# A change to a kernel

A Trainium2 kernel in raw Bass. Each change is traced through the code before it is run; then its result is given, and at the end why.

## The inputs

From the reference program:

~~~python
D_MODEL = 1024
BATCH = 1
SEQ = 512
DEPTH = 2
CHUNK = 64
N_META = 16
N_MIXERS = 2
D_FF = 4 * D_MODEL
EPS = 1e-6
M_HEADS = 8
M_DQK = D_MODEL // (2 * M_HEADS)
M_DV = D_MODEL // M_HEADS
M_QK = M_HEADS * M_DQK
M_V = M_HEADS * M_DV
M_IN = 2 * M_QK + 2 * M_V + 2 * M_HEADS
M_CHUNK = 64
A_HEADS = 8
A_DH = D_MODEL // (2 * A_HEADS)
A_DV = 2 * A_DH
Q_BLOCK = 128
SUBLN_EPS = 1e-5
N_MLSTM = (DEPTH + 1) // 2
N_DIFF = DEPTH // 2
kernel_name = "hybrid_mlstm_diffattn_stream_encoder"
_drawn_inputs = setup_inputs
def setup_inputs(seed: int = 0) -> dict:
    key = jax.random.key(seed)
    ks = jax.random.split(key, 16)
    nrm = jax.random.normal
    f32 = jnp.float32
    x = nrm(ks[0], (BATCH, SEQ, D_MODEL), f32)
    meta_tokens = nrm(ks[1], (N_META, D_MODEL), f32)
    norm_gains = 1.0 + 0.02 * nrm(ks[2], (DEPTH, 2, D_MODEL), f32)
    mlstm_w_in = nrm(ks[3], (N_MLSTM, D_MODEL, M_IN), f32) * D_MODEL ** -0.5
    ig_bias = 0.1 * nrm(ks[4], (N_MLSTM, M_HEADS), f32)
    fg_bias = jnp.linspace(3.0, 6.0, M_HEADS, dtype=f32)[None, :] + 0.1 * nrm(ks[5], (N_MLSTM, M_HEADS), f32)
    mlstm_b_gate = jnp.concatenate([ig_bias, fg_bias], axis=-1)
    mlstm_head_gain = 1.0 + 0.02 * nrm(ks[6], (N_MLSTM, M_V), f32)
    mlstm_w_out = nrm(ks[7], (N_MLSTM, M_V, D_MODEL), f32) * M_V ** -0.5
    diff_w_in = nrm(ks[8], (N_DIFF, D_MODEL, 3 * D_MODEL), f32) * D_MODEL ** -0.5
    diff_lambda = 0.1 * nrm(ks[9], (N_DIFF, 4, A_DH), f32)
    diff_head_gain = 1.0 + 0.02 * nrm(ks[10], (N_DIFF, A_HEADS * A_DV), f32)
    diff_w_out = nrm(ks[11], (N_DIFF, A_HEADS * A_DV, D_MODEL), f32) * (A_HEADS * A_DV) ** -0.5
    mlp_w_up = nrm(ks[12], (DEPTH, D_MODEL, D_FF), f32) * D_MODEL ** -0.5
    mlp_w_down = nrm(ks[13], (DEPTH, D_FF, D_MODEL), f32) * D_FF ** -0.5
    final_gain = 1.0 + 0.02 * nrm(ks[14], (D_MODEL,), f32)
    return {"x": x, "meta_tokens": meta_tokens, "norm_gains": norm_gains,
            "mlstm_w_in": mlstm_w_in, "mlstm_b_gate": mlstm_b_gate,
            "mlstm_head_gain": mlstm_head_gain, "mlstm_w_out": mlstm_w_out,
            "diff_w_in": diff_w_in, "diff_lambda": diff_lambda,
            "diff_head_gain": diff_head_gain, "diff_w_out": diff_w_out,
            "mlp_w_up": mlp_w_up, "mlp_w_down": mlp_w_down, "final_gain": final_gain}
def setup_inputs(seed=0):
    import zlib
    import numpy as np
    out = dict(_drawn_inputs(seed))
    spreads = {}
    factors = {'mlstm_head_gain': 5.08, 'diff_lambda': 8.0, 'diff_head_gain': 7.245, 'final_gain': 2.853}
    for name, (base, spread) in spreads.items():
        noise = np.random.default_rng([zlib.crc32(name.encode()), seed]).standard_normal(out[name].shape)
        drawn = base * np.exp(spread * noise) if base else spread * noise
        out[name] = __import__('jax').numpy.asarray(drawn.astype(out[name].dtype))
    for name, factor in factors.items():
        out[name] = (out[name] * factor).astype(out[name].dtype)
    return out
~~~

## The kernel

This version passes the check below. Parts that the changes do not touch are left out, as marked.

~~~python
from contextlib import ExitStack
import math
import concourse.bass as bass
from concourse import mybir
ALU = mybir.AluOpType
ACT = mybir.ActivationFunctionType
AX = mybir.AxisListType
F32 = mybir.dt.float32
F32R = mybir.dt.float32r
BF16 = mybir.dt.bfloat16
ds = bass.ds
P = 128
# ... lines 13 to 15 left out
T = NMETA + X
HALF = T // 2
CB = D // P
FF = 4096
GROUPS = FF // D
HEADS = 8
# ... lines 22 to 56 left out
SLOT = {"A11": 0, "A12": 1, "S2": 2, "S3": 3, "S1": 4, "S4": 5, "A22": 6}
# ... lines 58 to 63 left out
ALL = [(0, HALF), (HALF, HALF)]
# ... lines 65 to 67 left out
QSPLIT = 256
PIECES = [(0, 0, 256, B_S0, 0), (1, 128, 256, B_S0, 256),
# ... lines 70 to 72 left out
DCOL = [sum(q[2] - q[1] for q in PIECES[:n]) for n in range(len(PIECES) + 1)]
DW = DCOL[-1]
D_FULL = DCOL[-2]
# ... lines 76 to 96 left out
def exists(h):
    return not isinstance(h, int) or 0 <= h < HEADS
def program(nc, a, out):
    with ExitStack() as ctx:
# ... lines 101 to 125 left out
        tbuf = new("tbuf", [P, T])
        abuf_at = cursor[0]
        abuf = new("abuf", [P, T])
        acc = new("acc", [P, T])
        rb = new("rb", [P, T])
        ident = new("ident", [P, P])
        ones_r = new("ones_r", [P, P], F32R)
        ones = ones_r[:, :].bitcast(F32)
# ... lines 134 to 137 left out
        bias_i = new("bias_i", [HEADS, 1])
        bias_f = new("bias_f", [64, 1])
# ... lines 140 to 150 left out
        qkf, vf0, nf = (place(n, [P, T], F32, w0, limit) for n in ("qkf", "vf0", "nf"))
        sqh, sql = (place(n, [P, T], F32R, w0, limit) for n in ("sqh", "sql"))
        dmat = place("dmat", [P, DW], F32, w0, limit)
# ... lines 154 to 158 left out
        ks, qhs, qls, vh, vl, of, mbc, nmbc = (
# ... lines 160 to 170 left out
        for half, at in ((0, r0), (1, w0)):
# ... lines 172 to 178 left out
        t1 = place("t1", [P, HALF], F32, w0, limit)
# ... lines 180 to 182 left out
        gx, gabs, gexp, gln, glf, gone = (place(n, [64, T], F32, w0, a_end)
                                          for n in ("gx", "gabs", "gexp", "gln", "glf", "gone"))
        gi, gb, gu, gm, gnm = (place(n, [HEADS, T], F32, w0, a_end) for n in ("gi", "gb", "gu", "gm", "gnm"))
# ... lines 186 to 221 left out
        ps = ctx.enter_context(nc.psum_tensor("ps", [P, 8, 512], F32))
        gate_rows = nc.dram_tensor("gate_rows", [2 * HEADS, T], F32).ap()
        def sem(name):
            return ctx.enter_context(nc.semaphore(name))
        def sems(names):
            return [sem(n) for n in names.split()]
        raw_in = [sem(f"raw_in{i}") for i in range(RAW)]
        mrow_in = [sem(f"mrow_in{i}") for i in range(2)]
        nrow_in = [sem(f"nrow_in{i}") for i in range(2)]
        small_in, gains_in, more_in, meta_come, lamv_in, m_sent, nm_sent, out_sent = sems("small_in gains_in more_in meta_come lamv_in m_sent nm_sent out_sent")
        ones_made, consts, ident_made, gain_t, gain_rd, gw_zero, gwh_done, gw_ready = sems(
            "ones_made consts ident_made gain_t gain_rd gw_zero gwh_done gw_ready")
        x_t, hx_rd, meta_t0, hm_rd, ym_made, ym_hi, ym_lo = sems("x_t hx_rd meta_t0 hm_rd ym_made ym_hi ym_lo")
        split_hi, split_lo, unit_done, evac = sems("split_hi split_lo unit_done evac")
        h_ready, yh_done, y_ready, sq_done, acc_done, sum_done, ln_done, rb_ready = sems(
            "h_ready yh_done y_ready sq_done acc_done sum_done ln_done rb_ready")
        sqa_done, ah_done, a_ready = sems("sqa_done ah_done a_ready")
# ... lines 239 to 245 stand in the diff
            "stack_hi stack_lo v_t dexp dready emn_done")
        s_done, p_ready, pv_done, den_done, num_rd, den_sq, x_rd, ssq_done, t_rd = sems(
            "s_done p_ready pv_done den_done num_rd den_sq x_rd ssq_done t_rd")
        dsum_first, dsum_done, dsh_done, dsl_done = sems("dsum_first dsum_done dsh_done dsl_done")
        lsig, w_done, hln_done, e_done, rs_rd, z_mul, zh_rd, z_ready = sems(
            "lsig w_done hln_done e_done rs_rd z_mul zh_rd z_ready")
# ... lines 252 to 254 left out
        qhi_done, qlo_done, khi_done, klo_done, v_t1, vt_rd1, meta_t, meta_rd = sems(
            "qhi_done qlo_done khi_done klo_done v_t1 vt_rd1 meta_t meta_rd")
        pv_done1, pv_sq1, pv_rd1, ssq_done1, hln_done1, rs_rd1, z_mul1, zh_rd1 = sems(
# ... lines 258 to 261 left out
        rden_rd, e1_rd, attn_rd, at_t, at_rd, atl_rd = sems("rden_rd e1_rd attn_rd at_t at_rd atl_rd")
        mask_base, mask_half, mask_made, qm_done, vtl_rd1, metal_rd, vm_rd1, vm_dup, meta_dup = sems(
            "mask_base mask_half mask_made qm_done vtl_rd1 metal_rd vm_rd1 vm_dup meta_dup")
        lam_dve, lam_act = sems("lam_dve lam_act")
        hg_done, fsum, fln, frs, fmul_act, fmul_dve = sems("hg_done fsum fln frs fmul_act fmul_dve")
# ... lines 267 to 271 left out
        def halves(t):
            return t.rearrange("p (s n) -> p s n", s=2)
# ... lines 274 to 305 left out
        def _(sp):
# ... lines 307 to 312 left out
            sp.dma_start(bias_i[:, :], bg[0:HEADS, :]).then_inc(small_in, 16)
            sp.dma_start(bias_f[FG_ROW:FG_ROW + HEADS, :], bg[HEADS:2 * HEADS, :]).then_inc(small_in, 16)
            load_x(1)
            def load(slot, src, split=None):
                if split is not None:
                    sp.wait_ge(split_lo, split)
                sp.dma_start(raw[:, slot, :, :], src).then_inc(raw_in[slot], 16)
            def load_unit(slot, src, split):
                sp.wait_ge(split_lo, split)
# ... lines 322 to 325 left out
            def head0(h, split):
                for j in range(3):
                    if split is not None:
                        sp.wait_ge(split_lo, split + j)
# ... lines 330 to 376 left out
        def _(pool):
            nc.gpsimd.memset(ones, 1.0).then_inc(ones_made, 1)
            pool.wait_ge(ones_made, 1)
            nc.gpsimd.affine_select(out=ident[:, :], in_=ones, compare_op=ALU.is_equal, fill=0.0, base=0,
                                    pattern=[[-1, P]], channel_multiplier=1).then_inc(ident_made, 1)
            nc.gpsimd.memset(gwh[:, :, :].bitcast(F32), 0.0).then_inc(gw_zero, 1)
            nc.gpsimd.memset(gwl[:, :, :].bitcast(F32), 0.0).then_inc(gw_zero, 1)
            nc.gpsimd.memset(eps_d[:, :], EPS).then_inc(consts, 1)
            nc.gpsimd.memset(eps_s[:, :], SUBLN_EPS).then_inc(consts, 1)
            nc.gpsimd.memset(head_mean[:, :].bitcast(F32), 1.0 / P).then_inc(consts, 1)
            pool.wait_ge(consts, 3)
# ... lines 388 to 405 stand in the diff
                pool.dma_start(nmbc[p][:, :], gate_rows[ds(n + HEADS, 1), :].broadcast_to([P, T])).then_inc(nrow_in[p], 16)
            def step0(hd, par, pair):
# ... lines 408 to 414 stand in the diff
                        blk = dmat[0:w, c0:c0 + w]
                        last = nc.gpsimd.affine_select(out=blk, in_=blk, compare_op=ALU.is_ge, fill=0.0, base=0,
                                                       pattern=[[1, w]], channel_multiplier=-1)
# ... lines 418 to 423 stand in the diff
            for hd in range(-2, HEADS):
                step0(hd, hd % 2, hd // 2)
            pool.wait_ge(z_ready, HEADS)
            pool.dma_start(lamv[:, :, :], a["diff_lambda"][0:1].broadcast_to([P, 4, DQK])).then_inc(lamv_in, 16)
            pool.wait_ge(m_done, DONE[PAIRS - 5, "A22"])
# ... lines 429 to 452 left out
            with pool.Fori(0, HEADS - 1) as i:
                pool.wait_ge(sq_hi1, i + 1)
                nc.gpsimd.tensor_tensor(sql1[:, :], abuf[:, NMETA:T], sqh1[:, :].bitcast(F32),
                                        ALU.subtract).then_inc(sq_lo1, 1)
        @block.scalar
        def _(act):
            def copy(o, i, scale=1.0):
                return nc.scalar.activation(o, i, ACT.Copy, scale=scale)
            def split(u, k, layer):
                if k % 2 == 0:
                    o = u - (U_OUT0, U_OUT1)[layer]
                    act.wait_ge(raw_in[k // 2], 32 * layer + 16 + 16 * (o == 6) if k == 2 else 16 * layer + 16)
                wait(act, unit_done, u - RING + 1)
                copy(wh[:, k, :, :], raw[:, k // 2, :, P * (k % 2):P * (k % 2) + P]).then_inc(split_hi, 1)
            def split_unit(u, j, layer, head):
                act.wait_ge(unit_in[j], head * 16 + (CAME[layer][j] + 1) * 16)
                if layer == 0 and j == 0:
                    act.wait_ge(half_in, head * 16 + 16)
                wait(act, unit_done, u - 2)
                copy(wh[:, j, :, :], raw[:, j // 2, :, P * (j % 2):P * (j % 2) + P]).then_inc(split_hi, 1)
            def norm_prep(n, b, spans):
                t0 = spans[0][0]
                copy(yh[:, b, t0:T], h[:, b, t0:T], gains[:, 8 * n + b:8 * n + b + 1]).then_inc(yh_done, 1)
                act.wait_ge(acc_done, 8 * n + b)
                nc.scalar.activation(abuf[:, t0:T], h[:, b, t0:T], ACT.Square).then_inc(sq_done, 1)
            def norm_factor(n, spans, bank=B_SUM):
                act.wait_ge(sum_done, n + 1)
                src = ps[:, bank:bank + 2, 0:HALF] if len(spans) == 2 else ps[:, bank, 0:X]
                nc.scalar.activation(tokens(rb[:, :], spans), src, ACT.Ln, bias=eps_d[:, 0:1], scale=1.0 / D).then_inc(ln_done, 1)
                act.wait_ge(ln_done, n + 1)
                nc.scalar.activation(tokens(rb[:, :], spans), tokens(rb[:, :], spans), ACT.Exp, scale=-0.5).then_inc(rb_ready, 1)
# ... lines 484 to 493 left out
            for c in range(CB):
# ... lines 495 to 498 left out
                    copy(yh[:, :, 0:NMETA], ym[:, :, :]).then_inc(ym_hi, 1)
                wait(act, acc_done, c - 1)
                nc.scalar.activation((tbuf if c % 2 else abuf)[:, :], h[:, c, :], ACT.Square).then_inc(sq_done, 1)
                if c in (0, 2):
                    split_unit(c // 2, c // 2, 0, 0)
# ... lines 504 to 521 stand in the diff
                act.wait_ge(nrow_in[1 - par], pair * 16 + 16 * (par + 1))
                nc.scalar.activation(nmbc[1 - par][:, :], nmbc[1 - par][:, :], ACT.Exp, scale=2.0).then_inc(emn_done, 1)
            def step0(hd, par, pair):
                n1, nxt = hd + 1, exists(hd + 1)
                first = isinstance(hd, int) and hd < 0
                if exists(hd):
                    wait(act, pv_done, hd)
                    for n, (c0, c1) in enumerate(P_CUTS):
                        act.wait_ge(p_done, hd * len(P_CUTS) + (n + 1))
                        rows = 16 if c0 == D_FULL else P
                        copy(phi[0:rows, c0:c1], dmat[0:rows, c0:c1]).then_inc(ph_done, 1)
                if nxt and not first:
                    split_unit(n1 * 3 + 2, 2, 0, n1)
# ... lines 535 to 537 left out
                if exists(hd):
                    act.wait_ge(evac, hd * 3 + 3)
                    wait(act, w_done, hd)
                    nc.scalar.activation(tbuf[:, :], of[par][:, :], ACT.Abs).then_inc(lsig, 1)
                    act.wait_ge(lsig, hd * 3 + 1)
                    nc.scalar.activation(tbuf[:, :], tbuf[:, :], ACT.Exp, scale=-1.0).then_inc(lsig, 1)
                    act.wait_ge(lsig, hd * 3 + 2)
                    nc.scalar.activation(tbuf[:, :], tbuf[:, :], ACT.Ln, bias=1.0).then_inc(lsig, 1)
                if nxt:
                    act.wait_ge(evac, n1 * 3 + 1)
                    wait(act, s_done, hd)
                    copy(ks[1 - par][0:64, :], qkf[64:128, :])
# ... lines 550 to 555 stand in the diff
                        copy(gains[:, 32:56], ps[:, B_SUM, 64:88]).then_inc(ucol_rd, 1)
                if exists(hd):
                    act.wait_ge(pv_done, hd + 1)
                    wait(act, z_ready, hd)
                    wait(act, ssq_done, hd)
                    for b, t0, t1 in ((B_ND, 0, QSPLIT), (B_ND + 1, QSPLIT, T)):
                        copy(nf[:, t0:t1], ps[:, b, 0:t1 - t0], gains[:, ds(hd + 32, 1)])
                        last = nc.scalar.activation(abuf[:, t0:t1], ps[:, b, 0:t1 - t0], ACT.Square)
# ... lines 564 to 566 left out
                if nxt and not first:
                    decays(n1, par, pair)
                if exists(hd):
                    act.wait_ge(den_done, hd + 1)
                    nc.scalar.activation(acc[:, 0:QSPLIT], ps[:, B_ND, 0:QSPLIT], ACT.Square)
                    nc.scalar.activation(acc[:, QSPLIT:T], ps[:, B_ND + 1, 0:T - QSPLIT], ACT.Square).then_inc(den_sq, 1)
# ... lines 573 to 583 stand in the diff
                    if not nxt:
                        split(U_OUT0 + 3, 3, 0)
                    act.wait_ge(e_done, hd + 1)
                    nc.scalar.activation(acc[:, :], acc[:, :], ACT.Exp).then_inc(rs_rd, 1)
                if nxt:
                    act.wait_ge(v_t, n1 + 1)
                    wait(act, pv_done, hd)
# ... lines 591 to 599 stand in the diff
                    copy(ah[:, ds(hd, 1), :].rearrange("p o t -> p (o t)"), nf[:, :]).then_inc(zh_rd, 1)
            heads_loop(act, 1, step0, tail=0)
            def plain_hi(layer, i, m):
                act.wait_ge(m_raw[i % 2], 16 * (PAIRS // 2 * layer + i // 2 + 1))
                if i >= 2:
                    act.wait_ge(m_done, layer * N_DONE + last_plain_use(i, m))
# ... lines 606 to 608 left out
            def out_product(layer, base, n, spans):
                for k in range(8):
                    if k < 4:
                        split(base + k + 4, k, layer)
                    elif k < 6:
# ... lines 614 to 618 left out
            def mlp(layer, spans):
# ... lines 620 to 622 left out
                def form_hi(i, group):
                    act.wait_ge(s_made, 4 * (ranks + RANK[i] - 1) + (3 if group == "S23" else 4))
                    act.wait_ge(m_done, items + last_use(i, "S3" if group == "S23" else "S4"))
                    rows = slice(8, 16) if group == "S23" else slice(16, 24)
                    copy(hi[1 - i % 2][:, rows, :], lof[1 - i % 2][:, rows, :]).then_inc(m_hi, 1)
# ... lines 628 to 634 left out
                def snap(i):
                    act.wait_ge(m_done, items + DONE[i, "A11"])
                    wait(act, c_done, 7 * (ranks + RANK[i] - 1) - 7 + SUMS["U2"])
                    copy(t1[:, 0:w], ps[:, bank_of(i, "A11"), 0:w]).then_inc(t1_done, 1)
# ... lines 639 to 652 left out
                def last_down(i, m):
# ... lines 654 to 657 left out
                    else:
                        wait(act, acc_done, 32 + k)
                        nc.scalar.activation(abuf[:, NMETA:T], h[:, k, NMETA:T], ACT.Square).then_inc(sq_done, 1)
# ... lines 661 to 717 left out
            nc.scalar.activation(lam[:, 2:4], lam[:, 0:2], ACT.Exp).then_inc(lam_act, 1)
# ... lines 719 to 747 left out
            def step1(hd, par, pair):
# ... lines 749 to 776 left out
                if exists(hd - 1):
# ... lines 778 to 781 left out
                    wait(act, z_ready, hd + (HEADS - 1))
# ... lines 783 to 785 left out
                if exists(n1):
                    act.wait_ge(evac, n1 * 3 + (U_IN1 + 1))
# ... lines 788 to 804 left out
                if exists(n1):
                    act.wait_ge(evac, n1 * 3 + (U_IN1 + 2))
# ... lines 807 to 813 left out
                if exists(hd - 1):
                    act.wait_ge(ssq_done1, hd)
                    nc.scalar.activation(acc[:, NMETA:T], ps[:, B_PV1, :], ACT.Ln, bias=eps_s[:, 0:1]).then_inc(hln_done1, 1)
                    act.wait_ge(hln_done1, hd)
                    nc.scalar.activation(acc[:, NMETA:T], acc[:, NMETA:T], ACT.Exp, scale=-0.5).then_inc(rs_rd1, 1)
# ... lines 819 to 826 left out
            nc.scalar.activation(lam[:, 0:4], ps[:, 0, 0:4], ACT.Ln, bias=eps_d[:, 0:1], scale=1.0 / D).then_inc(fln, 1)
            act.wait_ge(fln, 1)
            nc.scalar.activation(lam[:, 0:4], lam[:, 0:4], ACT.Exp, scale=-0.5).then_inc(frs, 1)
# ... lines 830 to 834 left out
        def _(dve):
            V = nc.vector
            def split(u, k):
                dve.wait_ge(split_hi, u + 1)
                V.tensor_tensor(wl[:, k, :, :], raw[:, k // 2, :, P * (k % 2):P * (k % 2) + P],
                                wh[:, k, :, :].bitcast(F32), ALU.subtract).then_inc(split_lo, 1)
            def norm_prep(n, b, spans):
                t0 = spans[0][0]
                dve.wait_ge(yh_done, 8 * n + b + 1)
                V.scalar_tensor_tensor(yl[:, b, t0:T], h[:, b, t0:T], gains[:, 8 * n + b:8 * n + b + 1],
                                       yh[:, b, t0:T].bitcast(F32), ALU.mult, ALU.subtract).then_inc(y_ready, 1)
                dve.wait_ge(sq_done, 8 * n + b + 1)
                if b == 0:
                    V.tensor_copy(acc[:, t0:T], abuf[:, t0:T]).then_inc(acc_done, 1)
                else:
                    dve.wait_ge(acc_done, 8 * n + b)
                    V.tensor_tensor(acc[:, t0:T], acc[:, t0:T], abuf[:, t0:T], ALU.add).then_inc(acc_done, 1)
            def scaled(u, k, spans, dest, src=None):
                dve.wait_ge(unit_done, u + 1)
                V.tensor_tensor(tokens(dest, spans), src or banks(k, spans), tokens(rb[:, :], spans), ALU.mult).then_inc(evac, 1)
# ... lines 855 to 862 left out
            V.tensor_tensor(ym[:, :, :], h[:, :, 0:NMETA],
                            gains[:, 0:CB].rearrange("p (c o) -> p c o", o=1).broadcast_to([P, CB, NMETA]),
                            ALU.mult).then_inc(ym_made, 1)
# ... lines 866 to 869 left out
            V.tensor_copy(gwh[:, :, FG_ROW:FG_ROW + HEADS], graw[:, :, HEADS:2 * HEADS]).then_inc(gwh_done, 1)
            dve.wait_ge(gwh_done, 1)
            V.tensor_tensor(gwl[:, :, 0:HEADS], graw[:, :, 0:HEADS], gwh[:, :, 0:HEADS].bitcast(F32), ALU.subtract)
            V.tensor_tensor(gwl[:, :, FG_ROW:FG_ROW + HEADS], graw[:, :, HEADS:2 * HEADS],
                            gwh[:, :, FG_ROW:FG_ROW + HEADS].bitcast(F32), ALU.subtract).then_inc(gw_ready, 1)
            dve.wait_ge(ym_hi, 1)
            V.tensor_tensor(yl[:, :, 0:NMETA], ym[:, :, :], yh[:, :, 0:NMETA].bitcast(F32), ALU.subtract).then_inc(ym_lo, 1)
            def low(c):
                dve.wait_ge(yh_done, c + 1)
                V.scalar_tensor_tensor(yl[:, c, NMETA:T], ps[:, 4 + c % 2, :], gains[:, c:c + 1], yh[:, c, NMETA:T].bitcast(F32),
                                       ALU.mult, ALU.subtract).then_inc(y_ready, 1)
            for c in range(0, CB, 2):
                low(c)
                low(c + 1)
                if c in (0, 4):
                    split(c // 4, c // 4)
# ... lines 886 to 913 stand in the diff
            def column_sums(hd):
                d = dsum
                at = lambda n: dmat[:, DCOL[n]:DCOL[n + 1]]
                wait(dve, den_done, hd)
                V.tensor_tensor(d[:, 128:256], dmat[:, 128:256], at(1), ALU.add)
                V.tensor_copy(d[:, 0:128], dmat[:, 0:128])
                V.tensor_tensor(d[:, 256:528], at(2), at(4), ALU.add).then_inc(dsum_first, 1)
                dve.wait_ge(dsum_first, hd * 3 + 1)
                V.tensor_tensor(d[:, 256:528], d[:, 256:528], at(5), ALU.add).then_inc(dsum_first, 1)
                dve.wait_ge(dsum_first, hd * 3 + 2)
                V.tensor_tensor(d[:, 384:528], d[:, 384:528], at(3), ALU.add).then_inc(dsum_first, 1)
                dve.wait_ge(dsum_first, hd * 3 + 3)
                V.tensor_tensor(d[0:16, 512:528], d[0:16, 512:528], dmat[0:16, D_FULL:DW], ALU.add).then_inc(dsum_done, 1)
            def step0(hd, par, pair):
                n1, nxt = hd + 1, exists(hd + 1)
                first = isinstance(hd, int) and hd < 0
                if exists(hd):
# ... lines 931 to 938 left out
                    V.scalar_tensor_tensor(dm[0:16, D_FULL:DW], ps[0:16, B_S0 + 3, 272:288], SCORE_SCALE,
                                           dm[0:16, D_FULL:DW], ALU.mult, ALU.mult).then_inc(p_done, 1)
                    wait(dve, pv_done, hd)
                    for n, (c0, c1) in enumerate(P_CUTS):
                        rows = 16 if c0 == D_FULL else P
                        dve.wait_ge(ph_done, hd * len(P_CUTS) + (n + 1))
                        last = V.tensor_tensor(plo[0:rows, c0:c1], dm[0:rows, c0:c1],
                                               phi[0:rows, c0:c1].bitcast(F32), ALU.subtract)
                    last.then_inc(p_ready, 1)
                    column_sums(hd)
                    if nxt:
                        scaled(n1 * 3, 0, ALL, qkf[:, :])
                        split(n1 * 3 + 2, 2)
                    dve.wait_ge(dsh_done, hd + 1)
# ... lines 953 to 968 stand in the diff
                if nxt and not first:
                    wait(dve, v_t, n1)
                    scaled(n1 * 3 + 1, 1, ALL, vf0[:, :])
                if exists(hd):
# ... lines 973 to 981 stand in the diff
                    dve.wait_ge(x_rd, hd + 1)
                    V.scalar_tensor_tensor(acc[:, 0:QSPLIT], acc[:, 0:QSPLIT], EPS, ps[:, B_ND, 0:QSPLIT],
                                           ALU.mult, ALU.add)
                    V.scalar_tensor_tensor(acc[:, QSPLIT:T], acc[:, QSPLIT:T], EPS, ps[:, B_ND + 1, 0:T - QSPLIT],
                                           ALU.mult, ALU.add).then_inc(t_rd, 1)
                if nxt and not first:
                    split(n1 * 3 + 4, 1)
                if exists(hd):
                    dve.wait_ge(hln_done, hd + 1)
                    dve.wait_ge(w_done, hd + 1)
                    V.scalar_tensor_tensor(acc[:, :], acc[:, :], -0.5, of[par][:, :], ALU.mult, ALU.add).then_inc(e_done, 1)
                    if not nxt:
                        split(U_OUT0 + 3, 3)
# ... lines 995 to 1001 stand in the diff
                    V.tensor_tensor(nf[:, :], nf[:, :], acc[:, :], ALU.mult).then_inc(z_mul, 1)
                if nxt:
                    dve.wait_ge(vh_done, n1 + 1)
                    V.tensor_tensor(vl[1 - par][:, 0:4, :], ps[:, B_ND, :].rearrange("p (s e) -> p s e", e=P),
                                    vh[1 - par][:, 0:4, :].bitcast(F32), ALU.subtract)
                    V.tensor_tensor(vl[1 - par][0:16, 4, :], ps[0:16, B_ND + 1, 0:P],
                                    vh[1 - par][0:16, 4, :].bitcast(F32), ALU.subtract).then_inc(vl_done, 1)
                if exists(hd):
                    dve.wait_ge(zh_rd, hd + 1)
                    V.tensor_tensor(blk(al, hd), nf[:, :], blk(ah, hd).bitcast(F32), ALU.subtract).then_inc(z_ready, 1)
            heads_loop(dve, 1, step0, tail=0)
            def residual(u, k, b, spans, ready=None, src=None):
                dve.wait_ge(unit_done, u + 1)
                ins = V.tensor_tensor(tokens(h[:, b, :], spans), src or banks(k, spans), tokens(h[:, b, :], spans), ALU.add)
                ins.then_inc(evac, 1)
                if ready is not None:
                    dve.wait_ge(evac, u + 1)
                    V.nop().then_inc(h_ready, 1)
            def plain_lo(layer, i, m):
                dve.wait_ge(m_hi, layer * N_READY + READY[i, m])
                V.tensor_tensor(lo[1 - i % 2][:, slots(i, m), :], raw[:, i % 2, :, P * m:P * m + P],
                                hi[1 - i % 2][:, slots(i, m), :].bitcast(F32), ALU.subtract).then_inc(m_lo, 1)
# ... lines 1024 to 1031 left out
            def mlp(layer, spans):
# ... lines 1033 to 1050 left out
                def form_lo(i, group):
                    dve.wait_ge(s_made, 4 * (ranks + RANK[i]))
                    dve.wait_ge(m_hi, layer * N_READY + READY[i, group])
                    rows = slice(8, 16) if group == "S23" else slice(16, 24)
                    V.tensor_tensor(lo[1 - i % 2][:, rows, :], lof[1 - i % 2][:, rows, :],
                                    hi[1 - i % 2][:, rows, :].bitcast(F32), ALU.subtract).then_inc(m_lo, 1)
                def natural_lo(i, both):
                    dve.wait_ge(m_hi, layer * N_READY + READY[i, "A1" if both else "A22"])
                    rows, src = (slice(0, 8), raw[:, i % 2, :, 0:P]) if both else (slice(24, 28), raw[:, i % 2, 4:8, P:2 * P])
                    V.tensor_tensor(lo[1 - i % 2][:, rows, :], src, hi[1 - i % 2][:, rows, :].bitcast(F32),
                                    ALU.subtract).then_inc(m_lo, 1)
                def block_of(i, m):
                    return 8 * (4 * layer + i // 8) + 2 * (i % 8) + m
                def total(i, name):
                    base = 7 * (ranks + RANK[i] - 1)
                    p = lambda product: ps[:, bank_of(i, product), 0:w]
                    first, second = slice(t0, mid), slice(mid, T)
# ... lines 1068 to 1095 left out
                    V.tensor_tensor(o, x, y, ALU.add).then_inc(c_done, 1)
                def act_lo(i, m):
                    b, k = block_of(i, m), 2 * (i % 8) + m
                    dve.wait_ge(ah_done, b + 1)
                    V.tensor_tensor(al[:, k, t0:T], ab[m][:, t0:T], ah[:, k, t0:T].bitcast(F32), ALU.subtract).then_inc(a_ready, 1)
                def evacuate(i, m):
                    dve.wait_ge(m_done, items + DONE[i, m])
                    src = plain_out(layer, i, m)
                    if is_up(i):
# ... lines 1105 to 1107 left out
                        V.scalar_tensor_tensor(tokens(tb[m][:, :], spans), src, 0.0, tokens(rb[:, :], spans),
                                               ALU.max, ALU.mult).then_inc(m_evac, 1)
                        return
                    k = 2 * (i % 8) + m - 8
                    V.tensor_tensor(tokens(h[:, k, :], spans), src, tokens(h[:, k, :], spans), ALU.add).then_inc(m_evac, 1)
                    if i >= PAIRS - 4:
# ... lines 1114 to 1117 left out
                        else:
                            dve.wait_ge(sq_done, 32 + k + 1)
                            if k == 0:
                                V.tensor_copy(acc[:, NMETA:T], abuf[:, NMETA:T]).then_inc(acc_done, 1)
                            else:
                                dve.wait_ge(acc_done, 32 + k)
                                V.tensor_tensor(acc[:, NMETA:T], acc[:, NMETA:T], abuf[:, NMETA:T], ALU.add).then_inc(acc_done, 1)
                def scaled_y(b0):
                    dve.wait_ge(unit_done, (U_OUT0, U_OUT1)[layer] + 8)
                    dve.wait_ge(evac, (U_OUT0, U_OUT1)[layer] + 8)
                    dve.wait_ge(rb_ready, norm + 1)
                    for b in range(b0, b0 + 4):
                        V.scalar_tensor_tensor(yn[b // 2][:, b % 2, t0:T], h[:, b, t0:T], gain(b), rb[:, t0:T],
                                               ALU.mult, ALU.mult).then_inc(yn_done, 1)
# ... lines 1132 to 1278 left out
            def step1(hd, par, pair):
# ... lines 1280 to 1326 left out
                if isinstance(hd, int) and hd == HEADS:
                    dve.wait_ge(sq_hi1, HEADS)
                    V.tensor_tensor(sql1[:, :], abuf[:, NMETA:T], sqh1[:, :].bitcast(F32), ALU.subtract).then_inc(sq_lo1, 1)
                if exists(hd - 1):
                    dve.wait_ge(rs_rd1, hd)
                    V.tensor_tensor(zf[:, :], zf[:, :], acc[:, NMETA:T], ALU.mult).then_inc(z_mul1, 1)
# ... lines 1333 to 1347 left out
            for i in range(4):
                dve.wait_ge(out_t[1], i + 1)
                V.tensor_scalar(fin[:, i, X:D], ps[:, OUT_BANKS[i][1], :], lam[:, i:i + 1], None, ALU.mult).then_inc(fmul_dve, 1)
        @block.tensor
        def _(pe):
            mm = nc.tensor.matmul
            def blocks(u, slot, mh, ml, spans, bank, free, kb0=0, kb1=CB, block_wait=None):
                if kb0 == 0:
                    pe.wait_ge(split_lo, u + 1)
                    wait(pe, evac, free)
                for kb in range(kb0, kb1):
                    if block_wait is not None:
                        block_wait(kb)
# ... lines 1361 to 1371 left out
            def mean_squares(n, spans, bank=B_SUM):
                pe.wait_ge(acc_done, 8 * n + 8)
# ... lines 1374 to 1376 left out
            def y_block(n):
                return lambda kb: pe.wait_ge(y_ready, 8 * n + kb + 1)
            def z_block(layer):
                return lambda kb: pe.wait_ge(z_ready, HEADS * layer + kb + 1)
            def part0(n1, j, kb0, kb1):
                first = isinstance(n1, int) and n1 == 0
                if first and j == 2:
                    pe.wait_ge(ln_done, 1)
                bank = 2 * j if first else B_S0 if j == 1 else 0
                blocks(n1 * 3 + j, j, yh, yl, ALL, bank, 0 if first else n1 * 3 + min(j, 1), kb0, kb1)
            def out_part0(k, kb0, kb1):
                if kb0 == 0 and k > 0:
                    pe.wait_ge(p_ready, HEADS)
                blocks(U_OUT0 + k, k, ah, al, ALL, 2 * k, U_OUT0, kb0, kb1, z_block(0))
            def weighted(par, passes, done):
                seen = set()
                for n, (j, t0, t1, _, _) in enumerate(PIECES):
                    rows = TILES0[j][1]
                    b, c = (B_ND, t0) if t1 <= QSPLIT else (B_ND + 1, t0 - QSPLIT)
                    for i, (what, lo) in enumerate(passes):
# ... lines 1397 to 1399 left out
                        seen.add(b)
                last.then_inc(done, 1)
            def step0(hd, par, pair):
                n1, nxt = hd + 1, exists(hd + 1)
                first = isinstance(hd, int) and hd < 0
                if exists(hd):
                    pe.wait_ge(stack_lo, hd + 1)
                    wait(pe, p_ready, hd)
                    if isinstance(hd, int) and hd == 0:
                        pe.wait_ge(evac, 3)
                        pe.wait_ge(consts, 6)
                    for j, t0, t1, b, c in PIECES:
                        s0, rows = TILES0[j]
                        for m, q in enumerate((qhs[par], qls[par])):
                            last = mm(ps[0:rows, b, c:c + t1 - t0], ks[par][:, s0:s0 + rows], q[:, t0:t1],
                                      start=(m == 0), stop=(m == 1))
                    last.then_inc(s_done, 1)
                if nxt and not first:
                    part0(n1, 0, 0, CB)
                elif not nxt:
                    out_part0(0, 0, 6)
                if exists(hd):
                    pe.wait_ge(p_ready, hd + 1)
                    pe.wait_ge(vl_done, hd + 1)
                    v_hi, v_lo = lambda rows, j: vh[par][0:rows, j, :], lambda rows, j: vl[par][0:rows, j, :]
                    weighted(par, ((v_hi, False), (v_hi, True), (v_lo, False)), pv_done)
                if nxt and not first:
                    part0(n1, 1, 0, CB)
                elif not nxt:
                    out_part0(1, 0, 4)
                if exists(hd):
                    pe.wait_ge(num_rd, hd + 1)
                    pe.wait_ge(dsl_done, hd + 1)
                    for b, t0, t1 in ((B_ND, 0, QSPLIT), (B_ND + 1, QSPLIT, T)):
                        for m, d in enumerate((dsh, dsl)):
                            last = mm(ps[:, b, 0:t1 - t0], ones_r[:, :], d[:, t0:t1], start=(m == 0), stop=(m == 1))
                    last.then_inc(den_done, 1)
                if nxt:
                    part0(n1, 2, 0, 4)
                else:
                    out_part0(1, 4, 7)
                if exists(hd):
                    pe.wait_ge(den_sq, hd + 1)
                    pe.wait_ge(sq_lo, hd + 1)
                    for b, t0, t1 in ((B_ND, 0, QSPLIT), (B_ND + 1, QSPLIT, T)):
# ... lines 1445 to 1460 stand in the diff
                    wait(pe, t_rd, n1)
                    for s, (t0, w) in enumerate(TILES0):
                        o = ps[:, B_ND, P * s:P * (s + 1)] if w == P else ps[0:w, B_ND + 1, 0:P]
                        last = nc.tensor.transpose(o, vf0[:, t0:t0 + w], ident[:, :])
                    last.then_inc(v_t, 1)
            def turn_x(c):
# ... lines 1467 to 1484 left out
            for kb in range(CB):
                pe.wait_ge(y_ready, kb + 1)
                if kb + 2 < CB:
                    turn_x(kb + 2)
                if kb == 0:
                    pe.wait_ge(ym_lo, 1)
                for n, (w, m) in enumerate(((gwh, yh), (gwh, yl), (gwl, yh))):
                    for s, (t0, w_) in enumerate(ALL):
                        last = mm(ps[0:40, 6 + s, 0:w_], w[:, kb, :], m[:, kb, t0:t0 + w_],
                                  start=(kb == 0 and n == 0), stop=(kb == CB - 1 and n == 2))
# ... lines 1495 to 1506 stand in the diff
            for k in range(3):
                out_part0(k, 7, CB)
            pe.wait_ge(t_rd, HEADS)
            for k in range(3, 8):
                blocks(U_OUT0 + k, k % 4, ah, al, ALL, 2 * (k % 4), U_OUT0 + k - 3)
# ... lines 1512 to 1518 left out
            def mlp(layer, spans):
# ... lines 1520 to 1524 left out
                def plain(i, m, first, end):
                    if first == 0:
                        plain_waits(i, m)
                    b, half = plain_bank(layer, i, m), 1 - i % 2
                    mh, ml = (yh, yl) if is_up(i) else (ah, al)
                    for kb in range(first, end):
                        if (i, m) == (0, 0):
                            pe.wait_ge(y_ready, 8 * norm + kb + 1)
                        if not is_up(i) and i % 8 == 4 and m == 0:
                            pe.wait_ge(a_ready, 8 * (4 * layer + i // 8) + kb + 1)
# ... lines 1535 to 1540 left out
                def plain_waits(i, m):
                    pe.wait_ge(m_lo, ready + READY[i, m])
                    c = PLAINS[i, m] - 1
                    if i < 2:
                        pe.wait_ge(evac, u_out + 5 + 2 * i + m)
# ... lines 1546 to 1553 left out
                def product(i, name):
# ... lines 1555 to 1574 left out
                    row = 4 * SLOT[name]
# ... lines 1576 to 1602 left out
            def part(n1, j, kb0, kb1, block_wait=None):
                free = n1 * 3 + (U_IN1 + (-2, 0, 2)[j])
                first = isinstance(n1, int) and n1 == 0
# ... lines 1606 to 1610 left out
                blocks(n1 * 3 + (U_IN1 + j), j, yh, yl, SEQ if j == 0 else ALL, bank, free, kb0, kb1, block_wait)
# ... lines 1612 to 1658 left out
            def step1(hd, par, pair):
                n1, nxt = hd + 1, exists(hd + 1)
# ... lines 1661 to 1790 left out
~~~

## The check

Each version is built for the chip and then run in the instruction-level simulator with its race detector on. The run must end, and the outputs must be finite and agree with the reference within bounds. A version can fail by a data race, a semaphore race, a deadlock, NaN or inf, wrong values, a read of memory that it has not written, or a refusal by the build. The simulator fills memory that was never written with NaN and refuses most reads of bytes that still belong to an earlier tile.

## Change 1, to the kernel above

~~~diff
--- before.py
+++ after.py
@@ -239,7 +239,7 @@
         m_raw = [sem(f"m_raw{i}") for i in range(RAW)]
         m_hi, m_lo, s_made, m_done, c_done, m_relu, m_evac = sems("m_hi m_lo s_made m_done c_done m_relu m_evac")
         yn_done, t_made, th_done, tl_done, y2_hi, y2_lo, t1_done = sems("yn_done t_made th_done tl_done y2_hi y2_lo t1_done")
-        gate_mm, gate_dve, gate_act, u_t, ucol_rd = sems("gate_mm gate_dve gate_act u_t ucol_rd")
+        gate_mm, gate_dve, gate_act, u_t, ucol_rd, m_spread = sems("gate_mm gate_dve gate_act u_t ucol_rd m_spread")
         sq_hi, sq_lo, sq_hi1, sq_lo1 = sems("sq_hi sq_lo sq_hi1 sq_lo1")
         p_done, ph_done, vh_done, vl_done = sems("p_done ph_done vh_done vl_done")
         stack_hi, stack_lo, v_t, dexp, dready, emn_done = sems(
@@ -388,18 +388,15 @@
             for par in range(2):
                 nc.gpsimd.memset(qls[par][64:128, :].bitcast(F32), 0.0).then_inc(consts, 1)
             pool.wait_ge(consts, 5)
-            for c in range(1, CB):
+            for c in range(1, CB - 1):
                 pool.wait_ge(sq_done, c + 1)
                 wait(pool, acc_done, c if c > 1 else 0)
                 nc.gpsimd.tensor_tensor(acc[:, :], abuf[:, :] if c == 1 else acc[:, :], (abuf, tbuf)[c % 2][:, :],
                                         ALU.add).then_inc(acc_done, 2 if c == 1 else 1)
             nc.gpsimd.memset(gone[:, :], 1.0).then_inc(consts, 1)
             pool.wait_ge(consts, 6)
-            pool.wait_ge(gate_dve, 8)
+            pool.wait_ge(gate_dve, 7)
             pool.dma_start(gate_rows[0:HEADS, :], gm[:, :]).then_inc(m_sent, 16)
-            pool.wait_ge(gate_dve, 10)
-            pool.dma_start(gate_rows[HEADS:2 * HEADS, :], gnm[:, :]).then_inc(nm_sent, 16)
-            pool.wait_ge(m_sent, 16)
             def m_row(n, p):
                 pool.dma_start(mbc[p][:, :], gate_rows[ds(n, 1), :].broadcast_to([P, T])).then_inc(mrow_in[p], 16)
             def nm_row(n, p):
@@ -408,7 +405,8 @@
                 n1, n2 = hd + 1, hd + 2
                 if exists(n2):
                     wait(pool, dexp, n1)
-                    m_row(n2, par)
+                    if not (isinstance(hd, int) and n2 == 0):
+                        m_row(n2, par)
                 if exists(n1):
                     pool.wait_ge(dexp, n1 + 1)
                     for c0, w in DIAG:
@@ -418,6 +416,9 @@
                     last.then_inc(dready, 1)
                 if exists(n2):
                     if isinstance(hd, int) and n2 == 0:
+                        pool.wait_ge(gate_dve, 9)
+                        pool.dma_start(gate_rows[HEADS:2 * HEADS, :], gnm[:, :]).then_inc(nm_sent, 16)
+                        pool.wait_ge(m_sent, 16)
                         pool.wait_ge(nm_sent, 16)
                     wait(pool, x_rd, n1)
                     nm_row(n2, par)
@@ -504,18 +505,24 @@
             split_unit(2, 2, 0, 0)
             norm_factor(0, ALL, 4)
             fg = slice(FG_ROW, FG_ROW + HEADS)
-            act.wait_ge(gate_dve, 2)
-            nc.scalar.activation(gabs[fg, :], gx[fg, :], ACT.Abs).then_inc(gate_act, 1)
+            act.wait_ge(gate_dve, 1)
+            nc.scalar.activation(gabs[fg, :], gx[fg, :], ACT.Abs, bias=bias_f[fg, 0:1]).then_inc(gate_act, 1)
             act.wait_ge(gate_act, 1)
             nc.scalar.activation(gexp[fg, :], gabs[fg, :], ACT.Exp, scale=-1.0).then_inc(gate_act, 1)
             act.wait_ge(gate_act, 2)
             nc.scalar.activation(gln[fg, :], gexp[fg, :], ACT.Ln, bias=1.0).then_inc(gate_act, 1)
             def decays(n1, par, pair):
                 wait(act, dsum_done, n1)
-                act.wait_ge(mrow_in[1 - par], pair * 16 + 16 * (par + 1))
+                first = isinstance(n1, int) and n1 == 0
+                if first:
+                    act.wait_ge(m_spread, 1)
+                else:
+                    act.wait_ge(mrow_in[1 - par], pair * 16 + 16)
                 for n, (j, t0, t1, _, _) in enumerate(PIECES):
                     rows = TILES0[j][1]
-                    last = nc.scalar.activation(dmat[0:rows, DCOL[n]:DCOL[n + 1]], mbc[1 - par][0:rows, t0:t1], ACT.Exp,
+                    half = int(t0 >= QSPLIT)
+                    m = ps[0:rows, half, t0 - QSPLIT * half:t1 - QSPLIT * half] if first else mbc[1 - par][0:rows, t0:t1]
+                    last = nc.scalar.activation(dmat[0:rows, DCOL[n]:DCOL[n + 1]], m, ACT.Exp,
                                                 bias=ucol[0:rows, j, ds(n1, 1)], scale=-1.0)
                 last.then_inc(dexp, 1)
             def row(par, pair):
@@ -550,6 +557,8 @@
                     copy(qhs[1 - par][0:64, :], qkf[0:64, :])
                     copy(qhs[1 - par][64:128, :], qkf[0:64, :]).then_inc(stack_hi, 1)
                     if first:
+                        split_unit(3, 0, 0, 1)
+                        split_unit(4, 1, 0, 1)
                         act.wait_ge(u_t, 1)
                         copy(ucol[:, 0:4, :], ps[:, B_SUM, 0:32].rearrange("p (s g) -> p s g", s=4))
                         copy(ucol[0:16, 4, :], ps[0:16, B_SUM, 32:40])
@@ -573,11 +582,13 @@
                     if not nxt:
                         act.wait_ge(unit_done, U_OUT0)
                         split(U_OUT0 + 2, 2, 0)
-                if nxt:
+                if nxt and not first:
                     split_unit(n1 * 3 + 3, 0, 0, n1 + 1)
-                    if not first:
-                        split_unit(n1 * 3 + 4, 1, 0, n1 + 1)
-                        row(par, pair)
+                    split_unit(n1 * 3 + 4, 1, 0, n1 + 1)
+                    row(par, pair)
+                if first:
+                    act.wait_ge(ucol_rd, 1)
+                    decays(0, 1, -1)
                 if exists(hd):
                     act.wait_ge(t_rd, hd + 1)
                     nc.scalar.activation(acc[:, :], acc[:, :], ACT.Ln).then_inc(hln_done, 1)
@@ -591,9 +602,6 @@
                     copy(vh[1 - par][:, 0:4, :], ps[:, B_ND, :].rearrange("p (s e) -> p s e", e=P))
                     copy(vh[1 - par][0:16, 4, :], ps[0:16, B_ND + 1, 0:P]).then_inc(vh_done, 1)
                 if first:
-                    split_unit(4, 1, 0, 1)
-                    act.wait_ge(ucol_rd, 1)
-                    decays(0, 1, -1)
                     row(1, -1)
                 if exists(hd):
                     act.wait_ge(z_mul, hd + 1)
@@ -886,28 +894,39 @@
                 if c + 2 < CB:
                     x_out(c + 2)
                     x_out(c + 3)
+            dve.wait_ge(sq_done, CB)
+            dve.wait_ge(acc_done, CB - 1)
+            V.tensor_tensor(acc[:, :], acc[:, :], tbuf[:, :], ALU.add).then_inc(acc_done, 1)
             ig, fg = slice(0, HEADS), slice(FG_ROW, FG_ROW + HEADS)
             split(2, 2)
             dve.wait_ge(rb_ready, 1)
             dve.wait_ge(gate_mm, 1)
             V.tensor_tensor(halves(gx[fg, :]), ps[fg, 6:8, 0:HALF], halves(rb[fg, :]), ALU.mult).then_inc(gate_dve, 1)
-            dve.wait_ge(gate_dve, 1)
+            V.tensor_tensor(halves(gi[:, :]), ps[ig, 6:8, 0:HALF], halves(rb[ig, :]), ALU.mult).then_inc(gate_dve, 1)
+            dve.wait_ge(gate_act, 1)
             V.tensor_scalar(gx[fg, :], gx[fg, :], bias_f[fg, 0:1], None, ALU.add).then_inc(gate_dve, 1)
-            V.tensor_tensor(halves(gi[:, :]), ps[ig, 6:8, 0:HALF], halves(rb[ig, :]), ALU.mult).then_inc(gate_dve, 1)
+            scaled(0, 0, ALL, qkf[:, :])
             dve.wait_ge(gate_dve, 3)
-            V.tensor_scalar(gi[:, :], gi[:, :], bias_i[:, 0:1], None, ALU.add).then_inc(gate_dve, 1)
             dve.wait_ge(gate_act, 3)
             V.scalar_tensor_tensor(glf[ig, :], gx[fg, :], 0.0, gln[fg, :], ALU.min, ALU.subtract).then_inc(gate_dve, 1)
-            dve.wait_ge(gate_dve, 5)
+            dve.wait_ge(gate_dve, 4)
             dve.wait_ge(consts, 6)
             V.tensor_tensor_scan(gb[:, :], gone[ig, :], glf[ig, :], 0.0, ALU.mult, ALU.add).then_inc(gate_dve, 1)
+            dve.wait_ge(gate_dve, 5)
+            V.scalar_tensor_tensor(gu[:, :], gi[:, :], bias_i[:, 0:1], gb[:, :], ALU.add, ALU.subtract).then_inc(gate_dve, 1)
             dve.wait_ge(gate_dve, 6)
-            V.tensor_tensor(gu[:, :], gi[:, :], gb[:, :], ALU.subtract).then_inc(gate_dve, 1)
+            V.tensor_tensor_scan(gm[:, :], gu[:, :], gu[:, :], 0.0, ALU.max, ALU.max).then_inc(gate_dve, 1)
+            def stacks_lo(n1, par):
+                dve.wait_ge(stack_hi, n1 + 1)
+                q, k = qkf[0:64, :], qkf[64:128, :]
+                V.tensor_tensor(ks[1 - par][64:128, :], k, ks[1 - par][0:64, :].bitcast(F32), ALU.subtract)
+                V.tensor_tensor(qls[1 - par][0:64, :], q, qhs[1 - par][0:64, :].bitcast(F32),
+                                ALU.subtract).then_inc(stack_lo, 1)
+            stacks_lo(0, 1)
+            scaled(1, 1, ALL, vf0[:, :])
             dve.wait_ge(gate_dve, 7)
-            V.tensor_tensor_scan(gm[:, :], gu[:, :], gu[:, :], 0.0, ALU.max, ALU.max).then_inc(gate_dve, 1)
+            V.tensor_tensor(gnm[:, :], gb[:, :], gm[:, :], ALU.add).then_inc(gate_dve, 1)
             dve.wait_ge(gate_dve, 8)
-            V.tensor_tensor(gnm[:, :], gb[:, :], gm[:, :], ALU.add).then_inc(gate_dve, 1)
-            dve.wait_ge(gate_dve, 9)
             V.tensor_scalar(gnm[:, :], gnm[:, :], -1.0, NM_MAX, ALU.mult, ALU.min).then_inc(gate_dve, 1)
             def blk(t, j):
                 return t[:, ds(j, 1), :].rearrange("p o t -> p (o t)")
@@ -953,16 +972,11 @@
                     V.tensor_tensor(dsl[:, :], dsum[:, :], dsh[:, :].bitcast(F32), ALU.subtract).then_inc(dsl_done, 1)
                     dve.wait_ge(lsig, hd * 3 + 3)
                     V.scalar_tensor_tensor(of[par][:, :], of[par][:, :], 0.0, tbuf[:, :], ALU.min, ALU.subtract).then_inc(w_done, 1)
-                if nxt:
-                    if first:
-                        scaled(0, 0, ALL, qkf[:, :])
-                        scaled(1, 1, ALL, vf0[:, :])
-                        scaled(2, 0, ALL, of[0][:, :], ps[:, 4:6, 0:HALF])
-                    dve.wait_ge(stack_hi, n1 + 1)
-                    q, k = qkf[0:64, :], qkf[64:128, :]
-                    V.tensor_tensor(ks[1 - par][64:128, :], k, ks[1 - par][0:64, :].bitcast(F32), ALU.subtract)
-                    V.tensor_tensor(qls[1 - par][0:64, :], q, qhs[1 - par][0:64, :].bitcast(F32),
-                                    ALU.subtract).then_inc(stack_lo, 1)
+                if first:
+                    split(3, 0)
+                    scaled(2, 0, ALL, of[0][:, :], ps[:, 4:6, 0:HALF])
+                elif nxt:
+                    stacks_lo(n1, par)
                 if exists(hd):
                     dve.wait_ge(sq_hi, hd + 1)
                     V.tensor_tensor(sql[:, :], abuf[:, :], sqh[:, :].bitcast(F32), ALU.subtract).then_inc(sq_lo, 1)
@@ -973,9 +987,9 @@
                     dve.wait_ge(den_sq, hd + 1)
                     dve.wait_ge(emn_done, hd + 1)
                     V.tensor_tensor(acc[:, :], acc[:, :], nmbc[par][:, :], ALU.max).then_inc(x_rd, 1)
-                if nxt:
+                if nxt and not first:
                     split(n1 * 3 + 3, 0)
-                elif exists(hd):
+                elif exists(hd) and not nxt:
                     split(U_OUT0 + 2, 2)
                 if exists(hd):
                     dve.wait_ge(ssq_done, hd + 1)
@@ -995,7 +1009,6 @@
                 if nxt and not first:
                     scaled(n1 * 3 + 2, 0, ALL, of[1 - par][:, :])
                 if first:
-                    dve.wait_ge(ucol_rd, 1)
                     split(4, 1)
                 if exists(hd):
                     dve.wait_ge(rs_rd, hd + 1)
@@ -1445,16 +1458,22 @@
                         for m, sq in enumerate((sqh, sql)):
                             last = mm(ps[:, b, 0:t1 - t0], head_mean[:, :], sq[:, t0:t1], start=(m == 0), stop=(m == 1))
                     last.then_inc(ssq_done, 1)
-                if nxt:
+                if nxt and not first:
                     part0(n1, 2, 4, CB)
                 if first:
-                    pe.wait_ge(gate_dve, 7)
+                    pe.wait_ge(gate_dve, 6)
                     pe.wait_ge(rb_ready, 1)
                     for s, (t0, w) in enumerate(TILES0):
                         last = nc.tensor.transpose(ps[0:w, B_SUM, 8 * s:8 * s + 8], gu[:, t0:t0 + w],
                                                    ident[0:HEADS, 0:HEADS])
                     pe.wait_ge(more_in, 3 * 16)
                     nc.tensor.transpose(ps[:, B_SUM, 64:88], more_rows[:, :], ident[0:24, 0:24]).then_inc(u_t, 1)
+                    pe.wait_ge(gate_dve, 7)
+                    pe.wait_ge(evac, 1)
+                    for s, (t0, t1) in enumerate(((0, QSPLIT), (QSPLIT, T))):
+                        last = mm(ps[:, s, 0:t1 - t0], ones[0:1, :], gm[0:1, t0:t1], start=True, stop=True)
+                    last.then_inc(m_spread, 1)
+                    part0(n1, 2, 4, CB)
                     pe.wait_ge(ucol_rd, 1)
                 if nxt:
                     pe.wait_ge(evac, n1 * 3 + 2)
@@ -1495,12 +1514,12 @@
                 if kb == CB - 1:
                     last.then_inc(gate_mm, 1)
                     mean_squares(0, ALL, 4)
-                if kb >= 1:
+                if 1 <= kb < 6:
                     part0(0, 0, kb - 1, kb)
-                if kb >= 4:
+                if 4 <= kb < 6:
                     part0(0, 1, kb - 4, kb - 3)
-            part0(0, 0, 7, CB)
-            part0(0, 1, 4, CB)
+            part0(0, 0, 5, CB)
+            part0(0, 1, 2, CB)
             heads_loop(pe, 1, step0, tail=0)
             out_part0(0, 6, 7)
             out_part0(2, 0, 7)
~~~

### Trace

1. The diff in order.
 - New semaphore `m_spread`.
 - Pool: the loop over `c` stops at `CB - 1`; `gm` is sent at `gate_dve` 7; the `gnm` send and `m_sent` wait move into step0(-2); `m_row(0)` is skipped.
 - ACT: `gabs` takes the bias itself; `decays(0)` reads PSUM banks 0 and 1 instead of `mbc[0]`; `split_unit(3)`, `split_unit(4)` and `decays(0)` move earlier.
 - DVE: last `acc` add; gate chain renumbered to 9; `scaled(0)`, the stacks and `scaled(1)` come before `gnm`; `split(3, 0)` precedes `scaled(2)`.
 - PE: K=1 matmuls spread `gm` row 0 over banks 0 and 1; `part0(0, 2, 4, CB)` follows them; unit 0 and 1 blocks are redistributed.

2. `acc_done`. Pool gives 2 at c=1, then 1 each for c=2..6, so 7. DVE waits `acc_done` 7 and `sq_done` 8, adds `tbuf` (block 7 is odd) and makes 8. `mean_squares` waits for 8. The DVE loop before it needs only `yh_done` and PE's turns, which come earlier, so no cycle arises.

3. Gate counts. The increments are gx 1, gi 2, gx+bias 3, glf 4, gb 5, gu 6, gm 7, gnm 8 and 9. ACT computes |gx + bias| at 1, and DVE rewrites `gx` only after `dve.wait_ge(gate_act, 1)`, so the read precedes the overwrite. `gu` adds `bias_i` in the same instruction; its wait for 5 covers gi at 2. Pool's 7 and 9, and PE's 6 and 7, name the right producers.

4. Do `qkf` and `vf0`, now written mid-chain, overlap live gate rows? They and the gate tiles are placed from `w0`, but the lines that set `w0` are left out. The same holds for `dmat` against `gm`. This stays undecided and carries no weight.

5. `mrow_in`. Head 1 (hd=0, par 0, pair 0) waits `mrow_in[1]` ≥ 16, its first row. Head 2 (hd=1, par 1, pair 0) waits `mrow_in[0]` ≥ 16, now the first increment there because head 0 is skipped. Head 3 waits 32 on index 1. Each wait is exact. `m_row(1)` at hd=-1 follows `pool.wait_ge(m_sent, 16)` from hd=-2.

6. Head 0's units. `split_unit(3)` writes `wh[0]` after `unit_done` 1, `split_unit(4)` writes `wh[1]` after 2. PE completes units 0 and 1 before the heads loop: blocks 0..4 of unit 0 come inside the loop and 5..7 after; unit 1 has 0..1, then 2..7. `split_lo` runs 0, 1, 2, 3 in order, so `split(3, 0)` makes it 4.

7. The spread. `ones[0:1, :]` and `gm[0:1, t0:t1]` are both fp32 with K=1; the widths are 256 and 272, inside one bank's 512. Unit 0 lay in banks 0 and 1, and `pe.wait_ge(evac, 1)` means `scaled(0)` has read both. Unit 2's open group is in banks 4 and 5, which these clears do not touch, since the Trainium skill says a first matmul clears only the bank holding its output. The write side is ordered.

8. When do banks 0 and 1 get written again? ACT reads them in `decays(0)`: wait `m_spread` 1, then one Exp per piece, the last incrementing `dexp`. The next PE writer is `part0(1, 0, 0, CB)` in step0(0): there `first` is false and j is 0, so `bank = ... B_S0 if j == 1 else 0` gives bank 0, and `ALL` covers banks 0 and 1. Question: does PE know by then that `dexp` reached 1?

9. PE's waits from `m_spread` on:
 - `part0(0, 2, 4, CB)`: kb0 is 4, so no `split_lo` or `evac` wait.
 - `ucol_rd` 1: ACT raises it before `decays(0)`.
 - `evac` 2 from `scaled(1)`; `wait(pe, t_rd, 0)` asks for nothing.
 - transposes, `v_t`.
 - step0(0): `stack_lo` 1, `p_ready` 0, `evac` 3, `consts` 6, scores.
 - `part0(1, 0)`: `split_lo` 4 and `evac` free = 3 + min(0, 1) = 3.
 None names `dexp`, `dready` or `p_done`. The first wait behind the decays is `pe.wait_ge(p_ready, hd + 1)`, issued after `part0(1, 0)`.

10. Could one of these depend on the decays indirectly? `split_lo` 4 comes from `split(3, 0)`, which waits `split_hi` 4, raised by `split_unit(3)`; that precedes the `u_t` wait, hence `decays(0)`. `evac` 3 comes from `scaled(2)`, right after `split(3, 0)`, waiting `unit_done` 3 from PE itself. DVE's earlier waits, `stack_hi` 1 and the gate ones, also precede `decays(0)` on ACT. `consts` 6 comes from Pool at `gone`. So no chain passes through `dexp`. The unprinted lines of `blocks` are shared by all units; none is visible naming `dexp`.

11. Before the change this was harmless: `decays(0)` read `mbc[0]` in SBUF, and the last reader of banks 0 and 1 was `scaled(0)`, covered by `evac`. Now ACT's reads are a second reader that `evac` does not count. In time PE has half of unit 2, the transposes and the scores to do first, so the Exps probably finish earlier; elapsed time is not an order. The Trainium skill says the engines run independently and synchronise only through semaphores, and that TensorE against ScalarE on one bank and quadrant is a collision.

12. Remaining places. `split(4, 1)` loses the `ucol_rd` wait but keeps `split_hi` 5. `row(1, -1)` waits `nrow_in[0]`: -16 + 32 = 16, from `nm_row(0)`. No wait cycle turns up: ACT's decays need `m_spread`, which needs `gm` at 7; DVE gets there after `stack_hi` 1 and `unit_done` 2, both available earlier.

13. Forecast: the arithmetic and the counts hold, so values on a favourable schedule would be right. The fault is an unordered pair: ACT's reads of banks 0 and 1 in `decays(0)` against PE's writes of unit 3 there. It exists on every schedule as a missing edge, and the race detector is expected to report it; the aliasing question in step 4 would be the same class.

Verdict before the run: it fails with a data race (chance of passing: 13 in 100).

### Result

The version failed with a data race.

~~~text
PsumBankConflict: PSUM bank conflict (core 0): PE WRITE(ps) and the earlier Activation READ(ps) both use PSUM bank 0, partitions 0-31, and nothing orders them: the earlier instruction is Activation instruction #41 and engine PE is only synchronized with Activation instructions through #39.
Prior Instruction I-658 : ACT Activation out=[dt.float32@dmat_82_set+256:[[1360, 128], [1, 128]]] in=[dt.float32@ps_set+128:[[4096, 128], [1, 128]], dt.float32@ucol_71_set+8:[[40, 128], [1, 1]], -1, 0] func=ActivationFunctionType.Exp 
Current Instruction I-5596 :  PE Matmult wait:S[evac]>=3 out=[dt.float32@ps_set:[[4096, 128], [1, 264]]] in=[dt.float32r@yh_50_set:[[4224, 128], [1, 264]], dt.float32r@wh_54_set:[[4096, 128], [1, 128]]] start_tensor_calc=True stop_tensor_calc=False tile_size=(128, 128) tile_position=(0, 0) 
~~~

## Trying a fix

Steps 8 to 11 found this fault. Activation #41, which reads `ps` at +128 into `dmat` at +256, is the second piece of `decays(0)`. PE's I-5596, waiting only `evac` ≥ 3, opens unit 3 in bank 0. PE must wait for `dexp` 1 before that unit.

~~~diff
--- before.py
+++ after.py
@@ -1429,4 +1429,5 @@
                     last.then_inc(s_done, 1)
                 if nxt and not first:
+                    pe.wait_ge(dexp, n1)
                     part0(n1, 0, 0, CB)
                 elif not nxt:
~~~

At head 0 the wait asks for `dexp` 1, raised by the last Exp of `decays(0)`, so both banks are read before unit 3 writes them. Later heads ask for the increment of their own decays, which ACT issues one step earlier and which needs nothing from the waiting PE step, so no cycle is expected. Increments of `dexp` all come from ACT in order. Aliasing of tiles behind left-out lines remains the main risk. Chance of passing: 85 in 100.

The patched version passed the check.

The run confirms that this order was the missing one; the patched version was not run on a chip. The patch cures the fault, giving up at head 0 only the overlap of unit 3 with the Exps. At later heads the wait adds nothing: the `evac` wait already follows `hln_done`, which ACT raises after those decays. The `evac` ≥ 3 is the wait that the message prints on I-5596 itself; before it `blocks` also has `pe.wait_ge(split_lo, u + 1)`, here 4, which step 10 shows does not follow the Exps either.

## Why change 1 failed

The deciding rule is in the Trainium skill's PSUM page: two engines that use one PSUM bank and quadrant have to be ordered. Before the change the Exp read `mbc` in SBUF, so `evac` covered the last reader of these banks. The missing order is real on a chip too: an overlap would raise `PSUM_COLLISION`, and a write that came first would overwrite the copy of `gm` before it is read. Whether they overlap in time is not run.

The trace in hindsight. Steps 8 to 11 decided it. Step 12 is false where it says DVE reaches `gm` "after `stack_hi` 1 and `unit_done` 2": the scan that makes `gate_dve` 7 stands before `stacks_lo(0, 1)` and `scaled(1, ...)`, so of the unit waits only `unit_done` 1, in `scaled(0, ...)`, precedes it. Its conclusion of no wait cycle stands. Step 2's "only" is too narrow: the DVE loop also calls `split(0, 0)` and `split(1, 1)`, which wait for `split_hi` 1 and 2; ACT raises both in its own loop, at c = 0 and 2, so no cycle follows. Step 9's list leaves out `pe.wait_ge(ln_done, 1)` in `part0`, which `norm_factor` raises before the decays, so its conclusion stands too. Step 4 rested on the left-out lines that set `w0`; the patched version passes with the same placing, which settles that doubt in the simulator. Step 11's guess that the Exps probably finish earlier is not run.

To carry over. When a change moves an operand from SBUF into a PSUM bank, list the next access to that bank by another engine and check that its waits put it after the new reader's completion, directly or through another wait, and not only after the earlier evacuation count.
